# A change to a kernel

A Trainium2 kernel in raw Bass. Each change is traced through the code before it is run; then its result is given, and at the end why.

## The inputs

From the reference program:

~~~python
D_MODEL = 1024
BATCH = 1
SEQ = 256
DEPTH = 2
CTX_LEN = 256
GRID_W = 64
N_EVEN = (DEPTH + 1) // 2
N_ODD = DEPTH // 2
EPS = 1e-6
MLA_HEADS = 8
QK_NOPE = 64
QK_ROPE = 32
QK_HEAD = QK_NOPE + QK_ROPE
V_HEAD = 64
Q_LORA = 256
KV_LORA = 128
MLA_WIDTH = MLA_HEADS * V_HEAD
ROPE_BASE = 10000.0
ATTN_BLOCK = 128
S5_WIDTH = 512
S5_GROUP = 16
S5_GROUPS = S5_WIDTH // S5_GROUP
S5_STATE = 64
S5_MIN_STEP = 1e-3
S5_MAX_STEP = 1e-1
EVEN_IN = Q_LORA + KV_LORA + QK_ROPE + S5_WIDTH
EVEN_OUT = MLA_WIDTH + S5_WIDTH
HY_WIDTH = D_MODEL
FILT_EMB = 33
FILT_BANDS = (FILT_EMB - 1) // 2
FILT_HIDDEN = 64
SHORT_CONV = 3
HY_MIN_DECAY = -math.log(1e-2) / 1.5
HY_MAX_DECAY = -math.log(1e-2) / 0.3
N_EXPERTS = 64
TOP_K = 6
EXPERT_FF = 256
SHARED_FF = 256
ROUTE_SCALE = 2.5
MOE_BLOCK = 256
kernel_name = 'hybrid_mla_s5_hyena_moe_prefix_dit'
~~~

The reference program's inputs, by name, type and shape:

~~~text
x: float32 [1, 256, 1024]
c: float32 [1, 1024]
ctx: float32 [1, 256, 1024]
c_ctx: float32 [1024]
ada_w: float32 [2, 1024, 6144]
ada_b: float32 [2, 6144]
ev_w_in: float32 [1, 1024, 928]
mla_q_norm: float32 [1, 256]
mla_w_uq: float32 [1, 256, 768]
mla_kv_norm: float32 [1, 128]
mla_w_ukv: float32 [1, 128, 1024]
mla_q_qknorm: float32 [1, 96]
mla_k_qknorm: float32 [1, 96]
s5_lam_re: float32 [1, 2, 32, 64]
s5_lam_im: float32 [1, 2, 32, 64]
s5_log_step: float32 [1, 2, 32]
s5_b_re: float32 [1, 2, 32, 64, 16]
s5_b_im: float32 [1, 2, 32, 64, 16]
s5_c_re: float32 [1, 2, 32, 16, 64]
s5_c_im: float32 [1, 2, 32, 16, 64]
s5_d: float32 [1, 512]
s5_glu_w: float32 [1, 512, 512]
s5_glu_b: float32 [1, 512]
ev_w_out: float32 [1, 1024, 1024]
hy_w_in: float32 [1, 1024, 3072]
hy_conv_w: float32 [1, 3, 3072]
hy_conv_b: float32 [1, 3072]
hy_f_w1: float32 [1, 33, 64]
hy_f_b1: float32 [1, 64]
hy_f_w2: float32 [1, 64, 64]
hy_f_b2: float32 [1, 64]
hy_f_w3: float32 [1, 64, 2048]
hy_f_freq: float32 [1, 64]
hy_bias: float32 [1, 1024]
hy_w_out: float32 [1, 1024, 1024]
moe_router_w: float32 [2, 1024, 64]
moe_router_b: float32 [2, 64]
moe_w_gate: float32 [2, 64, 1024, 256]
moe_w_up: float32 [2, 64, 1024, 256]
moe_w_down: float32 [2, 64, 256, 1024]
moe_sh_gate: float32 [2, 1024, 256]
moe_sh_up: float32 [2, 1024, 256]
moe_sh_down: float32 [2, 256, 1024]
~~~

## The kernel

This version passes the check below. Parts that the changes do not touch are left out, as marked.

~~~python
import math
from contextlib import ExitStack
import numpy as np
import concourse.bass as bass
from concourse import mybir
F32 = mybir.dt.float32
U32 = mybir.dt.uint32
BF16 = mybir.dt.bfloat16
ALU = mybir.AluOpType
ACT = mybir.ActivationFunctionType
AX = mybir.AxisListType
P = 128
D = 1024
KD = D // P
L = 256
EPS = 1e-6
HEADS, NOPE, ROPE, VH = 8, 64, 32, 64
QKH = NOPE + ROPE
QL, KVL = 256, 128
G5, C5, N5 = 32, 16, 64
T5 = 8
NCH = 2 * L // T5
XCH = L // T5
NT5 = G5
GP = G5 // 2
TW = T5 * C5
UOFF = QL + KVL + ROPE
EVIN = UOFF + G5 * C5
NE, TOPK, FF = 64, 6, 256
ROUTE_SCALE = 2.5
HYW = 1024
FH, FE = 64, 33
RING = 6
S = 64
NP = NE // 2
FIRST = 4
FILL_AT = 10
CTAB_STEPS = 24
SG = 8
GD = 3
GU, HT, DN, ACC = 0, 1, 2, 4
OV_SEL, OV_INDEX, OV_TURNED, OV_HIDDEN, OV_HIDDEN_TURNED, OV_ROWS, OVD = 2, 8, 10, 11, 12, 13, 13
OVP = 6
RPT = TOPK
WEXP = KD * FF * 2 + (FF // P) * D
ADC = 512
NADC = 2 * 6 * D // ADC
TWO_PI = 2.0 * math.pi
PI_HI = 6.28125
PI_LO = TWO_PI - PI_HI
ROUND = 12582912.0
PI_SAFE = 3.1415925
def offsets(widths):
    out, at = {}, 0
    for name, width in widths:
        out[name] = (at, width)
        at += width
    return out, at
COLS, NCOLS = offsets((("ada_b", 2 * 48 * 2), ("c", KD * 2), ("qn", 2), ("kvn", 1), ("qqk", 1), ("kqk", 1),
# ... lines 60 to 63 left out
CST, NCST = offsets((("ident", P), ("cos", L), ("sin", L), ("swap", QKH), ("eye16", C5), ("pick", 2 * HEADS - 1), ("fold", 2)))
MCST, NMCST = offsets((("tri", P), ("iota", S), ("iota_more", L - S), ("tok", 2), ("row", 2), ("beyond", 1)))
HCST, NHCST = offsets((("fc", 2 * L), ("fs", 2 * L), ("ic", 2 * L), ("is", 2 * L), ("decay", 2 * HYW), ("zemb", L)))
class Chain:
    def __init__(self, eng, semaphore, sem):
        self.eng, self.own, self.sem, self.n, self.counts = eng, semaphore, sem, 0, {}
    def __call__(self, ins):
        self.n += 1
        ins.then_inc(self.own, 1)
        self.eng.wait_ge(self.own, self.n)
    def then(self, ins, name):
        self.counts[name] = self.counts.get(name, 0) + 1
        ins.then_inc(self.sem(name), 1)
        self.eng.wait_ge(self.sem(name), self.counts[name])
def program(nc, A):
    with ExitStack() as ctx:
        sems = {}
        def sem(name):
            if name not in sems:
                sems[name] = ctx.enter_context(nc.semaphore(name))
            return sems[name]
        NAR = 53120
        ar = ctx.enter_context(nc.sbuf_tensor("arena", [P, NAR], F32))
        ps = ctx.enter_context(nc.psum_tensor("ps", [P, 8, 512], F32))
        scr = {n: nc.dram_tensor(n, sh, F32, kind="Internal").ap()
# ... lines 89 to 91 left out
        def region(width):
            a = top[0]
            top[0] += width
            assert top[0] <= NAR, top
            return a
        def at(a, width, rows=P):
            return ar[0:rows, a:a + width]
# ... lines 99 to 104 left out
        def cst(name, rows=P):
            a, w = CST[name]
            return at(r_cst + a, w, rows)
        def col(name, i=0, n=1, rows=P):
            return at(r_cols + COLS[name][0] + i, n, rows)
        def tiles(a, k, n, rows=P):
            return at(a, k * n, rows).rearrange("p (k t) -> p k t", k=k)
# ... lines 112 to 141 left out
        U = tiles(rf, G5, NCH)
# ... lines 143 to 162 left out
        def s5(name):
            a, w = S5P[name]
            v = at(rh + a, w)
            return v if w == NT5 else v.rearrange("p (t c) -> p t c", c=C5)
        def sm(i, n=1):
            return at(ri + NT5 * i, NT5 * n)
# ... lines 169 to 181 left out
        sgs, hTs = at(m3, 2 * L), tiles(m3 + 2 * L, 2, L)
# ... lines 183 to 187 left out
        selg = at(m2 + 2 * D, 2 * SG * S).bitcast(BF16).rearrange("p (b t e s) -> p b t e s", b=2, t=2, e=SG)
# ... lines 189 to 192 left out
        wtab = at(r_tab + 6 * NE, NP)
        tokf = at(r_tab + 6 * NE + NP, NP)
        idx = at(r_tab + 6 * NE + 2 * NP, NP).bitcast(U32)
# ... lines 196 to 199 left out
        rtb = m1 + 4 * WEXP
        rw = tiles(rtb + 24 * NE, KD, NE)
        NR = 4
        rparts = at(rtb + 16 * NE, NE * NR).bitcast(BF16).rearrange("p (t e c) -> p t e c", t=2, c=NR)
        def mcst(name, i=0, n=None):
            a, w = MCST[name]
            return at(r_mc + a + i, w if n is None else n)
        def gate_up(slot, k):
            return wring[:, slot, k * 2 * FF:(k + 1) * 2 * FF]
        def w_down(slot, f, c):
            a = 2 * KD * FF + f * D + c * 512
            return wring[:, slot, a:a + 512]
        def slot_of(e):
            return e % RING
        def w_landed(li, e):
            return 16 * (li * len(range(slot_of(e), NE, RING)) + e // RING + 1)
        def acc(k):
            return ps[:, ACC + k // 2, (k % 2) * L:(k % 2 + 1) * L]
        def overflow(li, eng, body):
            r = eng.value_load(flags[:, li:li + 1], min_val=0, max_val=L)
            for s in range(1, L // S):
                with eng.If(r > s * S):
                    with eng.Fori(0, NE) as i:
                        body(s, i)
                eng.nop()
# ... lines 225 to 233 left out
        HR, HS = tiles(ff0 + 10240, 2, HYW), tiles(ff0 + 12288, 2, HYW)
# ... lines 235 to 241 left out
        YR, YS = tiles(ff0 + 6144, 2, HYW), tiles(ff0 + 8192, 2, HYW)
        ytmp = tiles(ff0 + 4096, 2, HYW)
        assert hsc + 1040 <= NAR, hsc
        def hcst(name, k=2, rows=P):
            a, w = HCST[name]
            v = at(hc0 + a, w, rows)
            return v if k == 1 else v.rearrange("p (k t) -> p k t", k=k)
        def scol(li, j, k, m=0):
            return mod[:, li, j, k, m:m + 1]
        score_bank = (0, 1, 5)
        def turn_bank(i):
            return 7 if i < FILL_AT - 1 else 6 if i < FILL_AT + HEADS - 2 else 1
        def ada_chunk(pe, i, halves):
            for half in halves:
                pe.wait_ge(sem(f"ada_in{half}"), 16 * (i - FIRST + 1))
                if half == 0:
                    pe.wait_ge(sem("adrow_ready"), i)
                    pe.wait_ge(sem("modc_ready"), i - FIRST)
                for k in range(4):
                    last = pe.matmul(ps[32 * k:32 * k + 2, 7, :], sc[:, 4 * half + k], ada_half[:, half, k], start=half == 0, stop=half == 1)
                last.then_inc(sem("ada_used" if half == 0 else "ada_mm"), 1)
        def ada_turn(pe, i):
            pe.wait_ge(sem("adrow_ready"), i + 1)
            for j in range(4):
                last = pe.matmul(ps[:, turn_bank(i), 2 * j:2 * j + 2], adline[:, j * P:(j + 1) * P], cst("fold"), start=True, stop=True)
            last.then_inc(sem("ada_turned"), 1)
        def ada_evict(act, f, ch, i):
            act.wait_ge(sem("ada_mm"), i + 1)
            act.wait_ge(sem("ada_turned"), i)
            ch.then(f(adline, ps[:, 7, :], ACT.Copy), "adrow_ready")
        def ada_copy(act, f, ch, i):
            act.wait_ge(sem("ada_turned"), i + 1)
            ch.then(f(modc[:, 4 * i:4 * i + 4].rearrange("p c m -> p (c m)"), ps[:, turn_bank(i), 0:8], ACT.Copy), "modc_ready")
        def turned(act, f, ch, n):
            h, t = n // 2, n % 2
            act.wait_ge(sem("pT_mm"), n + 1)
            if h >= 2:
                act.wait_ge(sem("pv_mm"), h - 1)
            ch.then(f(pT[:, h % 2, :, t * P:(t + 1) * P], ps[:, 2 + n % 2, :].rearrange("p (k q) -> p k q", k=4), ACT.Copy), "pT_ready")
        def attend_out(dve, ch, h):
            dve.wait_ge(sem("pv_mm"), h + 1)
            rows = slice((h % 2) * VH, (h % 2 + 1) * VH)
            ch.then(dve.tensor_copy(att[rows, h // 2], ps[rows, 4, 0:L]), "att_ready")
        block = ctx.enter_context(nc.Block())
        @block.sync
        def _(sp):
            def load(dst, src, name, n=16):
                sp.dma_start(dst, src).then_inc(sem(name), 16)
            def ada_load(i):
                for half in range(2):
                    if i == FIRST:
                        sp.wait_ge(sem("ada_mm"), 3)
                    elif half == 0:
                        sp.wait_ge(sem("ada_used"), i - FIRST)
                    else:
                        sp.wait_ge(sem("ada_mm"), i)
                    load(ada_half[:, half], A["ada_w"][i][:, 4 * half:4 * half + 4], f"ada_in{half}")
            load(at(r_cols, NCOLS), A["cols"], "small_in")
# ... lines 300 to 308 left out
            ada_load(FIRST)
            sp.wait_ge(sem("u_evicted"), 4)
            load(scr["u_scr"].rearrange("(i p) t c -> p i (t c)", p=P), u_sb.rearrange("p i t c -> p i (t c)"), "uscr_out")
            sp.wait_ge(sem("uscr_out"), 16)
            for t in range(T5):
                load(U[t * C5:(t + 1) * C5], scr["u_scr"][:, t].rearrange("(g p) c -> p g c", p=C5), "U_in")
            for i in range(FIRST + 1, FILL_AT + HEADS):
                ada_load(i)
            sp.wait_ge(sem("pv_mm"), HEADS)
            load(w_out, A["ev_w_out"], "wout_in")
            load(glu_w, A["glu_w"], "glu_in")
            ada_load(FILL_AT + HEADS)
            sp.wait_ge(sem("kk_ready"), 2)
            load(scr["k_scr"], kk.rearrange("p g j c -> p g (j c)"), "kscr_out")
            sp.wait_ge(sem("kscr_out"), 16)
            for t in range(T5):
                for g2 in range(2):
                    load(toep[t * C5:(t + 1) * C5].rearrange("p (g b) m -> p g b m", b=2)[:, :, g2],
                         scr["k_scr"][g2 * C5:(g2 + 1) * C5, :, (T5 - 1 - t) * C5:(2 * T5 - 1 - t) * C5], "toep_in")
            for i in range(FILL_AT + HEADS + 1, NADC):
                ada_load(i)
            def moe_loads(li):
                sp.wait_ge(sem("x_mixed"), li + 1)
                load(rw, A["router_w"][li], "rw_in")
                load(at(rtb, NE), A["router_b"][li:li + 1].broadcast_to([P, NE]), "rw_in")
                load(at(r_mc, NMCST), A["mcst"], "rw_in")
                load(wring[:, 5], A["w_shared"][li], "w_shared")
                for e in range(4):
                    load(wring[:, e], A["w_experts"][li, e], f"w_slot{e}")
                sp.wait_ge(sem("hrow_ready"), 4 * (li + 1))
                load(scr["h_scr"].rearrange("(t p) n -> p t n", p=P), xg[:, 0:2], "hscr_out")
                sp.wait_ge(sem("idx_ready"), li + 1)
                load(wring[:, 4], A["w_experts"][li, 4], "w_slot4")
                sp.wait_ge(sem("sh_down"), li + 1)
                load(wring[:, 5], A["w_experts"][li, 5], "w_slot5")
                for e in range(RING, NE):
                    sp.wait_ge(sem("dn_mm"), li * NP + (e - RING) // 2 + 1)
                    load(wring[:, slot_of(e)], A["w_experts"][li, e], f"w_slot{slot_of(e)}")
                sp.wait_ge(sem("dn_mm"), (li + 1) * NP)
                def more(s, i):
                    sp.wait_ge(sem(f"ov_d{li}"), i * OVD + OVD * NE * (s - 1) + 1)
                    sp.dma_start(wring[:, 0], A["w_experts"][li, i]).then_inc(sem(f"ov_w{li}"), 16)
                overflow(li, sp, more)
            moe_loads(0)
            sp.wait_ge(sem("moe_x"), 1)
            for i in range(6):
                if i >= 3:
                    sp.wait_ge(sem("hy_proj"), i - 2)
                load(hyw[:, i % 3], A["hy_w_in"][i], f"hyw_in{i % 3}")
                if i == 0:
# ... lines 359 to 361 left out
                    load(f_w3, A["f_w3"], "fw_in")
            sp.wait_ge(sem("hy_proj"), 6)
            load(hyo, A["hy_w_out"], "hyo_in")
            moe_loads(1)
            sp.wait_ge(sem("moe_x"), 2)
            load(A["out"], xT, "out_done")
            sp.wait_ge(sem("out_done"), 16)
        @block.gpsimd
        def _(pool):
# ... lines 371 to 381 left out
            for k in range(NCH):
                a = k % 2 if k < NCH // 2 else 2 + k - NCH // 2
                b = (k + 1) % 2 if k + 1 < NCH // 2 else 2 + k + 1 - NCH // 2
                ins = pool.tensor_tensor(t1, A8, st[:, a], ALU.mult)
                ch(ins)
                ch(pool.tensor_tensor(t2, B8, st[:, a, ::-1], ALU.mult))
                ch(pool.tensor_tensor(t1, t1, est[:, k], ALU.add))
                ch(pool.tensor_tensor(st[:, b], t1, t2, ALU.add))
            pool.wait_ge(sem("ctab_ready"), 1)
            ch.then(pool.tensor_copy(stb, st[:, 1 + XCH:1:-1].rearrange("p s r (g d) -> p s r g d", d=2)[:, :, :, :, 1]), "scan_done")
            def moe_pool(li):
                def gather(out, index, name):
                    pool.indirect_dma_start(out, None, scr["h_scr"], bass.IndirectOffsetOnAxis(index, 0), bounds_check=L - 1,
                                            oob_is_err=False).then_inc(sem(name), 16)
                def stand(name, count):
                    pool.wait_ge(sem(name), count)
                    ch.then(pool.tensor_tensor(pads, ones[:, 0:1], ones[:, 0:1], ALU.add), "stood")
                pool.wait_ge(sem("hscr_out"), 16 * (li + 1))
                stand("idx_ready", li + 1)
                for n in range(NP):
                    if n >= GD:
                        stand("tx_mm", li * NP + n - GD + 1)
                    gather(xg[:, n % GD], idx[:, n:n + 1], f"gath{n % GD}")
                def more(s, i):
                    pool.wait_ge(sem(f"ov_d{li}"), i * OVD + OVD * NE * (s - 1) + OV_INDEX)
                    pool.wait_ge(sem(f"ov_t{li}"), i + NE * (s - 1) + 1)
                    pool.tensor_tensor(ov_pad, ones[:, 0:1], ones[:, 0:1], ALU.add).then_inc(sem(f"ov_t{li}"), 1)
                    gather(xg[0:S, 0], ib[:, 0:1], f"ov_q{li}")
                pool.memset(ov_pad, 0.0).then_inc(sem(f"ov_t{li}"), 1)
                overflow(li, pool, more)
            pads, ov_pad = at(r_pad, 1), at(r_pad + 1, 1)
            moe_pool(0)
            moe_pool(1)
        @block.tensor
        def _(pe):
            def mm(out, lhsT, rhs, start, stop, skip=False):
                return pe.matmul(out, lhsT, rhs, start=start, stop=stop, skip_group_check=skip)
            def sum_squares(src, bank, n):
                for k in range(KD):
                    last = mm(ps[:, bank, 0:n], ones, src[:, k], k == 0, k == KD - 1)
                return last
            def chunk_kernels(half):
                if half == 0:
                    pe.wait_ge(sem("ctab_ready"), 1)
                    pe.wait_ge(sem("pT_ready"), 2 * HEADS)
                    pe.wait_ge(sem("att_ready"), HEADS)
                else:
                    pe.wait_ge(sem("kk_ready"), 1)
                for t in range(16 * half, 16 * half + 16):
                    g, d = t // 2, t % 2
                    bank, off = 3 + (t % 16) // 4, (t % 4) * TW
                    o = ps[0:2 * C5, bank, off:off + TW]
                    j0 = 0 if d == 0 else 1
                    mm(o, bdr[:, t], ctr[:, g, d, j0:j0 + T5].rearrange("p j c -> p (j c)"), True, False)
                    last = mm(o, bdi[:, t], ctn[:, g, d, j0:j0 + T5].rearrange("p j c -> p (j c)"), False, True)
                last.then_inc(sem("kk_mm"), 1)
            def b_matrices(q):
                pe.wait_ge(sem("bt_ready"), q + 1)
                for r in range(2):
                    for hb in range(2):
                        n = 4 * q + 2 * r + hb
                        if n >= 2:
                            pe.wait_ge(sem("bm_evicted"), n - 1)
                        for t in range(4):
                            last = pe.transpose(ps[:, 2 * (n % 2), t * P:(t + 1) * P], bt[:, q % 2, r, hb * 4 + t], ident)
                        last.then_inc(sem("bt_turned"), 1)
            def first_turn(i):
                pe.wait_ge(sem("adrow_ready"), i + 1)
                for j in range(4):
                    last = mm(ps[:, 3, 8 * i + 2 * j:8 * i + 2 * j + 2], adrow[:, i % 2, j * P:(j + 1) * P], cst("fold"), True, True)
                last.then_inc(sem("ada_turned"), 1)
# ... lines 453 to 479 left out
            def proj_u(i):
                for k in range(KD):
                    last = mm(ps[:, 3 + i, :], w_in[:, k, UOFF + i * P:UOFF + (i + 1) * P], hT[:, k], k == 0, k == KD - 1)
                last.then_inc(sem("proj_mm"), 1)
# ... lines 484 to 489 left out
            pe.wait_ge(sem("squared"), 4)
            mm(ps[:, 1, :], ones, sql[:, 1], True, True).then_inc(sem("norm_mm"), 1)
            b_matrices(0)
            proj_u(2)
# ... lines 494 to 508 left out
            for h in range(HEADS):
                if h >= 3:
                    pe.wait_ge(sem("kh_evicted"), h - 2)
                mm(ps[0:NOPE, h % 3, :], w_ukv[:, h * P:h * P + NOPE], kvl, True, True).then_inc(sem("head_mm"), 1)
            for t in range(4):
                pe.wait_ge(sem("qh_evicted"), t + 1)
                mm(ps[:, 3 + t, :], kvl[:, t * P:(t + 1) * P],
                   w_ukv.rearrange("p (h n) -> p h n", h=HEADS)[:, :, NOPE:P], True, True).then_inc(sem("head_mm"), 1)
            ada_chunk(pe, 5, (0, 1))
            def pick(h):
                return at(r_cst + CST["pick"][0] + HEADS - 1 - h, HEADS, QKH)
# ... lines 520 to 533 left out
            def estimates(b):
                if b >= 4:
                    pe.wait_ge(sem("est_ready"), b - 3)
                for t in range(8):
                    tile, r = (b // 2) * 8 + t, b % 2
                    for g2 in range(2):
                        last = mm(ps[g2 * N5:(g2 + 1) * N5, 3 + b % 4, t * NCH:(t + 1) * NCH], bm[:, tile, r, g2 * N5:(g2 + 1) * N5],
                                  U[:, 2 * (tile // 2) + g2], True, True)
                last.then_inc(sem("head_mm"), 1)
# ... lines 543 to 550 left out
            def over_features(o, h, a, n):
                return mm(o, ident[0:HEADS, h:h + 1].broadcast_to([HEADS, QKH]), rkq[:, a:a + n], True, True)
# ... lines 553 to 570 left out
            for b in range(4):
                mm(ps[0:QKH, b, :], cst("swap", QKH), qh[:, 2 * b:2 * b + 2].rearrange("p h t -> p (h t)"), True, True).then_inc(sem("rot_mm"), 1)
            for b in range(4):
                if b == 3:
                    pe.wait_ge(sem("rope_done"), 1)
                mm(ps[0:QKH, (4, 5, 6, 0)[b], :], cst("swap", QKH), kh[:, 2 * b:2 * b + 2, L:2 * L], True, True).then_inc(sem("rot_mm"), 1)
            ada_turn(pe, 7)
            ada_chunk(pe, 8, (0, 1))
            pe.wait_ge(sem("rope_done"), 10)
            def scores(n):
                h, t = n // 2, n % 2
                if n >= 3:
                    pe.wait_ge(sem("exp_done"), n - 2)
                mm(ps[:, score_bank[n % 3], :], qh[:, h, t * P:(t + 1) * P], kh[:, h], True, True).then_inc(sem("scores_done"), 1)
            def attend(h):
                pe.wait_ge(sem("pT_ready"), 2 * h + 2)
                if h >= 2:
                    pe.wait_ge(sem("att_ready"), h - 1)
                o = ps[(h % 2) * VH:(h % 2 + 1) * VH, 4, 0:L]
                for k in range(4):
                    last = mm(o, vt[:, k, h * VH:(h + 1) * VH], pT[:, h % 2, k], k == 0, k == 3)
                last.then_inc(sem("pv_mm"), 1)
# ... lines 593 to 658 left out
            for j in range(KD):
                for k in range(4, KD):
                    last = mm(ps[:, j // 2, (j % 2) * L:(j % 2 + 1) * L], w_out[:, k, j * P:(j + 1) * P], zT[:, k - 4], False, k == KD - 1, skip=True)
                last.then_inc(sem("mix_mm"), 1)
            def moe_pe(li):
                def turn(out, in_, one, first):
                    return mm(out, in_, one, True, True) if first else pe.transpose(out, in_, one)
                def gate_up_half(n, k0):
                    for k in range(k0, k0 + 4):
                        for g in range(2):
                            rows = slice(g * S, (g + 1) * S)
                            last = mm(ps[rows, GU, :], xgT[:, n % 2, k, rows], gate_up(slot_of(2 * n + g), k), k == 0, k == KD - 1)
                    return last
                def turn_rows(n):
                    pe.wait_ge(sem(f"gath{n % GD}"), 16 * (li * len(range(n % GD, NP, GD)) + n // GD + 1))
                    for k in range(KD):
                        last = turn(ps[:, DN + k // 4, (k % 4) * P:(k % 4 + 1) * P], xg[:, n % GD, k * P:(k + 1) * P], ident, k == 0)
                    last.then_inc(sem("tx_mm"), 1)
                def to_tokens(n, ks):
                    for k in ks:
                        last = mm(acc(k), yb[:, k * P:(k + 1) * P], oh[:, n % 2], False, n == NP - 1, skip=True)
                    return last
                pe.wait_ge(sem("squared"), 5 + 3 * li)
                sum_squares(sqX, 4, L).then_inc(sem("norm_mm"), 1)
                pe.wait_ge(sem("moe_h"), li + 1)
                pe.wait_ge(sem("rw_in"), 48 * (li + 1))
                for t in range(2):
                    for k in range(KD):
                        last = mm(ps[:, 5, t * NE:(t + 1) * NE], hX[:, k, t * P:(t + 1) * P], rw[:, k], k == 0, k == KD - 1)
                last.then_inc(sem("logits"), 1)
                for t in range(2):
                    for c in range(2):
                        for k in range(4):
                            last = pe.transpose(ps[:, 2 * t + c, k * P:(k + 1) * P], hX[:, 4 * c + k, t * P:(t + 1) * P], ident)
                        last.then_inc(sem("hrow_mm"), 1)
                pe.wait_ge(sem("w_shared"), 16 * (li + 1))
                for c in range(4):
                    for k in range(KD):
                        last = mm(ps[:, 6 + c // 2, (c % 2) * L:(c % 2 + 1) * L], gate_up(5, k)[:, c * P:(c + 1) * P], hX[:, k], k == 0, k == KD - 1)
                    if c % 2:
                        last.then_inc(sem("sh_gu"), 1)
                pe.wait_ge(sem("route"), 2 * (li + 1))
                pe.wait_ge(sem("hrow_ready"), 4 * (li + 1))
                m0, m1_ = at(rtb + 10 * NE, NE), at(rtb + 11 * NE, NE)
                mm(ps[:, 0, 0:NE], mcst("tri"), m0, True, True)
                mm(ps[:, 0, NE:2 * NE], ones, m0, True, False)
                mm(ps[:, 0, NE:2 * NE], mcst("tri"), m1_, False, True)
                mm(ps[:, 0, 2 * NE:3 * NE], ones, m0, True, False)
                mm(ps[:, 0, 2 * NE:3 * NE], ones, m1_, False, True).then_inc(sem("pos_mm"), 1)
                for q in range(NE // SG):
                    pe.wait_ge(sem("sel_ready"), li * (NE // SG) + q + 1)
                    for e in range(SG * q, SG * q + SG):
                        rows = slice((e % 2) * S, (e % 2 + 1) * S)
                        for t in range(2):
                            last = mm(ps[rows, 1, NR * (e // 2):NR * (e // 2 + 1)], selg[:, q % 2, t, e % SG], rparts[:, t, e], t == 0, t == 1, skip=True)
                    last.then_inc(sem("tab_mm"), 1)
                pe.wait_ge(sem("sh_hidden"), li + 1)
                for k in range(KD):
                    for f in range(2):
                        last = mm(acc(k), w_down(5, f, k // 4)[:, (k % 4) * P:(k % 4 + 1) * P], hTs[:, f], k % 2 == 0 and f == 0, False, skip=True)
                last.then_inc(sem("sh_down"), 1)
                turn_rows(0)
                for n in range(NP):
                    for e in (2 * n, 2 * n + 1):
                        pe.wait_ge(sem(f"w_slot{slot_of(e)}"), w_landed(li, e))
                    pe.wait_ge(sem("xt_act"), li * NP + n + 1)
                    pe.wait_ge(sem("xt_dve"), li * NP + n + 1)
                    if n == 0:
                        pe.wait_ge(sem("idx_ready"), li + 1)
                    else:
                        pe.wait_ge(sem("h_done"), li * NP + n)
                    gate_up_half(n, 0)
                    if n >= 1:
                        pe.wait_ge(sem("y_act"), li * NP + n)
                        pe.wait_ge(sem("y_dve"), li * NP + n)
                    if n + 1 < NP:
                        turn_rows(n + 1)
                    gate_up_half(n, 4).then_inc(sem("gu_mm"), 1)
                    if n >= 1:
                        pe.wait_ge(sem("oh_ready"), li * NP + n)
                        to_tokens(n - 1, range(0, 6))
                    pe.wait_ge(sem("h_done"), li * NP + n + 1)
                    for f in range(2):
                        last = turn(ps[:, HT, f * P:(f + 1) * P], hh[:, f * P:(f + 1) * P], ident, f == 0)
# ... lines 743 to 749 left out
                    for c in range(2):
                        for f in range(2):
                            for g in range(2):
                                rows = slice(g * S, (g + 1) * S)
                                last = mm(ps[rows, DN + c, :], hT2[:, f, rows], w_down(slot_of(2 * n + g), f, c), f == 0, f == 1)
                    last.then_inc(sem("dn_mm"), 1)
                pe.wait_ge(sem("y_act"), (li + 1) * NP)
# ... lines 757 to 790 left out
            def filter_rows(t):
                for j in range(4):
                    mm(ps[:, 4 + j, :], hid[:, 1, t * P:(t + 1) * P], f_w3[:, j * 512:(j + 1) * 512], True, True).then_inc(sem("filter_mm"), 1)
            pe.wait_ge(sem("squared"), 6)
            sum_squares(sqX, 6, L).then_inc(sem("norm_mm"), 1)
            pe.wait_ge(sem("hy_h"), 1)
            for i in range(6):
# ... lines 798 to 804 left out
                if i == 0:
                    pe.wait_ge(sem("fw_in"), 64)
                    mm(ps[0:FH, 4, 0:L], f_w1, hcst("zemb", 1, FE), True, True).then_inc(sem("filter_mm"), 1)
                if i == 1:
                    pe.wait_ge(sem("hid_ready"), 1)
                    mm(ps[0:FH, 5, 0:L], f_w2, hid[:, 0], True, True).then_inc(sem("filter_mm"), 1)
                if i == 2:
                    pe.wait_ge(sem("hid_ready"), 2)
# ... lines 813 to 862 left out
        def _(act):
            ch = Chain(act, sem("act_chain"), sem)
            def f(out, in_, func, **kw):
                return act.activation(out, in_, func, **kw)
            act.wait_ge(sem("small_in"), 32)
            ch.then(f(sc, col("c", 0, 16).rearrange("p (k m) -> p k m", m=2), ACT.Silu), "sc_ready")
            def rms(bank, n, count, name, rows=P, width=D, out=None):
                act.wait_ge(sem(name), count)
                return f(out if out is not None else stx[:, 0:n], ps[0:rows, bank, 0:n], ACT.Sqrt, scale=1.0 / width, bias=at(r_eps, 1, rows))
# ... lines 872 to 899 left out
            def u_evict(i):
                act.wait_ge(sem("proj_mm"), 4 + i)
                ch.then(f(u_sb[:, i], ps[:, 3 + i, :].rearrange("p (c t) -> p t c", t=T5), ACT.Copy), "u_evicted")
            def b_evict(q):
                for n in range(4 * q, 4 * q + 4):
                    act.wait_ge(sem("bt_turned"), n + 1)
                    r, hb = n // 2 % 2, n % 2
                    ch.then(f(bm[:, 8 * q + 4 * hb:8 * q + 4 * hb + 4, r], ps[:, 2 * (n % 2), :].rearrange("p (t m) -> p t m", t=4), ACT.Copy), "bm_evicted")
# ... lines 908 to 924 left out
            def square_head(n):
                if n >= 3:
                    act.wait_ge(sem("rot_mm"), n - 2)
                src = qh[:, 2 * n:2 * n + 2].rearrange("p h t -> p (h t)") if n < 4 else kh[:, n - 4]
                ch.then(f(sqh[:, n % 3], src, ACT.Square), "sq_head")
# ... lines 930 to 981 left out
            def moe_act(li):
# ... lines 983 to 987 left out
                for n in range(4):
                    act.wait_ge(sem("hrow_mm"), 4 * li + n + 1)
                    ch.then(f(xg[:, n // 2, (n % 2) * 512:(n % 2 + 1) * 512], ps[:, n, :], ACT.Copy), "hrow_ready")
                act.wait_ge(sem("sh_gu"), 2 * li + 1)
                f(sgs, ps[:, 6, :], ACT.Silu).then_inc(sem("sh_sg"), 1)
                def turned_rows(n):
                    act.wait_ge(sem("tx_mm"), li * NP + n + 1)
                    f(xgT[:, n % 2, 0:4].rearrange("p k t -> p (k t)"), ps[:, DN, :], ACT.Copy).then_inc(sem("xt_act"), 1)
# ... lines 996 to 1005 left out
                def more(s, i):
                    act.wait_ge(sem(f"ov_p{li}"), i * OVP + OVP * NE * (s - 1) + 3)
                    f(sg[0:S], ps[0:S, GU, 0:FF], ACT.Silu).then_inc(sem(f"ov_a{li}"), 1)
# ... lines 1009 to 1041 left out
        def _(dve):
            ch = Chain(dve, sem("dve_chain"), sem)
            tt, ts, stt = dve.tensor_tensor, dve.tensor_scalar, dve.scalar_tensor_tensor
            M, AD, SU = ALU.mult, ALU.add, ALU.subtract
# ... lines 1046 to 1052 left out
            def cmul(o, a, b, t):
                ch(tt(t, a[1], b[1], M))
                ch(tt(o[0], a[0], b[0], M))
                ch(tt(o[0], o[0], t, SU))
                ch(tt(t, a[1], b[0], M))
                ch(tt(o[1], a[0], b[1], M))
                ch(tt(o[1], o[1], t, AD))
            def reduced(out, x, t, quarter):
                ch(ts(t, x, 1.0 / TWO_PI, 0.25 * quarter, M, AD))
                ch(ts(t, t, ROUND, None, AD))
                ch(ts(t, t, ROUND, None, SU))
                ch(stt(out, t, -PI_HI, x, M, AD))
                ch(stt(out, t, -PI_LO, out, M, AD))
                if quarter:
                    ch(ts(out, out, quarter * math.pi / 2, None, AD))
                ch(ts(out, out, PI_SAFE, -PI_SAFE, ALU.min, ALU.max))
# ... lines 1069 to 1080 left out
            def p_(a, b):
                return pw[:, 0, a:b], pw[:, 1, a:b]
            def pb(a, n):
                return tuple(pw[:, r, a:a + 1].broadcast_to([P, n, NT5]) for r in range(2))
# ... lines 1085 to 1106 left out
            def over(v):
                return v.rearrange("p (t c) -> p t c", c=1).broadcast_to([P, NT5, C5])
# ... lines 1109 to 1117 left out
            def inv_rms(n):
                rms_n[0] += 1
                dve.wait_ge(sem("rms_ready"), rms_n[0])
                ch(dve.reciprocal(rsx[:, 0:n], stx[:, 0:n]))
            def scaled(dst, src, r, li, m, jsh):
                ch(tt(dst, src, r.unsqueeze(1).broadcast_to([P, KD, L]), M))
                modulated(dst, li, m, jsh)
            def modulated(dst, li, m, jsh):
                for k in range(KD):
                    ch(ts(dst[:, k], dst[:, k], scol(li, jsh + 1, k, m), scol(li, jsh, k, m), M, AD))
# ... lines 1128 to 1134 left out
                    def B(r):
                        return fb[:, r].rearrange("p (g d) c -> p g d c", d=2)[:, gs, d].unsqueeze(2).broadcast_to([P, 4, T5, C5])
                    def W(r):
                        v = pw[:, r, 0:8].rearrange("p j (g d) -> p g d j", d=2)[:, gs, d]
                        v = v[:, :, ::-1] if d == 0 else v
                        return v.unsqueeze(3).broadcast_to([P, 4, T5, C5])
# ... lines 1141 to 1184 left out
                def C(v):
                    return v[:, gs, d].unsqueeze(2).broadcast_to([P, 8, 9, C5])
                def W(r):
                    v = pw[:, r, :].rearrange("p j (g d) -> p g d j", d=2)[:, :, d]
                    v = v if d == 0 else v[:, :, ::-1]
                    return v[:, gs].unsqueeze(3).broadcast_to([P, 8, 9, C5])
# ... lines 1191 to 1255 left out
            def moe_dve(li):
# ... lines 1257 to 1261 left out
                def T(i, n=1):
                    return at(rtb + NE * i, NE * n)
                ch(ts(T(2, 2), T(2, 2), 1.0, None, AD))
                ch(dve.reciprocal(T(2, 2), T(2, 2)))
                for t in range(2):
                    s_, b_, top, eq, cum = T(2 + t), T(4), at(rtb + NE * 5, 8), T(7), T(8)
                    gt, w_ = T(10 + t), T(12 + t)
                    need = at(rtb + NE * 9, 1)
                    ch(tt(b_, s_, T(0), AD))
                    ch(dve.max(top, b_))
                    ch(ts(gt, b_, top[:, TOPK - 1:TOPK], None, ALU.is_gt))
                    ch(ts(eq, b_, top[:, TOPK - 1:TOPK], None, ALU.is_equal))
                    ch(dve.tensor_reduce(need, gt, AX.X, AD))
                    ch(ts(need, need, -1.0, float(TOPK), M, AD))
# ... lines 1276 to 1282 left out
                    ch(ts(rt[:, t, :, 1], w_, need, ROUTE_SCALE, M, M))
                    ch(ts(rt[:, t, :, 0], gt, 0.0, mcst("tok", t, 1), M, AD))
                rest = T(21, 2).rearrange("p (t e) -> p t e", t=2)
                ch(dve.tensor_copy(rparts[:, :, :, 0], rt[:, :, :, 0]))
                ch(dve.tensor_copy(rparts[:, :, :, 1], rt[:, :, :, 1]))
                ch(tt(rest, rt[:, :, :, 1], rparts[:, :, :, 1], SU))
                ch(dve.tensor_copy(rparts[:, :, :, 2], rest))
                ch(tt(rest, rest, rparts[:, :, :, 2], SU))
                ch(dve.tensor_copy(rparts[:, :, :, 3], rest))
                dve.wait_ge(sem("pos_mm"), li + 1)
                for t in range(2):
                    ch(stt(pos[:, t], ps[:, 0, t * NE:(t + 1) * NE], 1.0, T(10 + t), AD, M))
                    ch(ts(pos[:, t], pos[:, t], -1.0, None, AD))
                ch(dve.tensor_reduce(at(rtb + NE * 9, 1), ps[:, 0, 2 * NE:3 * NE], AX.X, ALU.max))
                ch(dve.tensor_copy(flags[:, li:li + 1], at(rtb + NE * 9, 1, 1)))
                def one_hot(out, slots, e):
                    return tt(out, slots.unsqueeze(1).broadcast_to([P, 2, S]), pos[:, :, bass.ds(e, 1)].broadcast_to([P, 2, S]), ALU.is_equal)
                def one_hots(b, e):
                    for t in range(2):
                        ins = tt(selg[:, b, t], mcst("iota").unsqueeze(1).broadcast_to([P, SG, S]),
                                 pos[:, t, e:e + SG].unsqueeze(2).broadcast_to([P, SG, S]), ALU.is_equal)
                    ins.then_inc(sem("sel_ready"), 1)
                NG = NE // SG
                for q in range(NG):
                    if q >= 2:
                        dve.wait_ge(sem("tab_mm"), li * NG + q - 1)
                    one_hots(q % 2, q * SG)
                dve.wait_ge(sem("tab_mm"), NG * (li + 1))
                tab = ps[:, 1, 0:NR * NP].rearrange("p (e c) -> p e c", c=NR)
                tok = at(rtb + 14 * NE, NP)
                ch(ts(tok, tab[:, :, 0], 0.0, mcst("beyond"), ALU.is_equal, M))
                ch(tt(tok, tok, tab[:, :, 0], AD))
                ch(ts(idx, tok, -1.0, None, AD))
                ch(ts(tokf, tab[:, :, 0], -1.0, None, AD))
                ch(dve.tensor_copy(wtab, tab[:, :, 1]))
                ch(tt(wtab, wtab, tab[:, :, 2], AD))
                ch(tt(wtab, wtab, tab[:, :, 3], AD))
                ch.then(dve.memset(T(15), 0.0), "idx_ready")
                dve.wait_ge(sem("sh_gu"), 2 * li + 2)
                dve.wait_ge(sem("sh_sg"), li + 1)
                tt(hTs.rearrange("p f t -> p (f t)"), sgs, ps[:, 7, :], M).then_inc(sem("sh_hidden"), 1)
                def turned_rows(n):
                    dve.wait_ge(sem("tx_mm"), li * NP + n + 1)
                    dve.tensor_copy(xgT[:, n % 2, 4:8].rearrange("p k t -> p (k t)"), ps[:, DN + 1, :]).then_inc(sem("xt_dve"), 1)
                turned_rows(0)
                for n in range(NP):
                    if n >= 2:
                        dve.wait_ge(sem("sc_mm"), li * NP + n - 1)
                    ts(oh[:, n % 2], mcst("iota", 0, L), tokf[:, n:n + 1], None, ALU.is_equal).then_inc(sem("oh_ready"), 1)
                    if n + 1 < NP:
                        turned_rows(n + 1)
                    dve.wait_ge(sem("sg_ready"), li * NP + n + 1)
                    if n >= 1:
                        dve.wait_ge(sem("ht_mm"), li * NP + n)
                    stt(hh, sg, wtab[:, n:n + 1], ps[:, GU, FF:2 * FF], M, M).then_inc(sem("h_done"), 1)
                    dve.wait_ge(sem("ht_mm"), li * NP + n + 1)
                    if n >= 1:
# ... lines 1340 to 1346 left out
                def more(s, i):
                    ovd, ovp = sem(f"ov_d{li}"), sem(f"ov_p{li}")
                    base, own = NE * (s - 1), [0]
                    def oc(ins):
                        own[0] += 1
                        ins.then_inc(ovd, 1)
                        dve.wait_ge(ovd, i * OVD + OVD * base + own[0])
                    oc(one_hot(sel[:, 0], mcst("iota_more", (s - 1) * S, S), i))
                    oc(dve.tensor_copy(sel[:, 1, :, 0:2], rt[:, :, bass.ds(i, 1)].rearrange("p t e c -> p t (e c)")))
                    dve.wait_ge(ovp, i * OVP + OVP * base + 1)
                    found = ps[0:S, HT, 0:2]
                    oc(ts(ov[:, 1:2], found[:, 0:1], 0.0, mcst("beyond")[0:S], ALU.is_equal, M))
                    oc(tt(ov[:, 1:2], ov[:, 1:2], found[:, 0:1], AD))
                    oc(ts(ib[:, 0:1], ov[:, 1:2], -1.0, None, AD))
                    oc(dve.tensor_copy(ov[:, 0:1], found[:, 1:2]))
                    oc(ts(ov[:, 3:4], found[:, 0:1], -1.0, None, AD))
                    oc(dve.memset(ov[:, 2:3], 0.0))
                    oc(ts(oh[0:S, 0], mcst("iota", 0, L)[0:S], ov[:, 3:4], None, ALU.is_equal))
                    dve.wait_ge(ovp, i * OVP + OVP * base + 2)
                    oc(dve.tensor_copy(xgT[:, 0, :, 0:S].rearrange("p (h k) t -> p h k t", h=2),
# ... lines 1367 to 1382 left out
            def filter_argument(i):
                dve.wait_ge(sem("filter_mm"), i + 1)
                if i == 1:
                    dve.wait_ge(sem("hid_ready"), 1)
                a, t = at(hsc + L, L, FH), at(hsc + 2 * L, L, FH)
                ch(ts(a, ps[0:FH, 4 + i, 0:L], col("fb1" if i == 0 else "fb2", rows=FH), col("freq", rows=FH), AD, M))
                reduced(at(hsc, L, FH), a, t, 0)
                ch.then(ts(t, t, 0.0, None, M), "hid_arg")
            def filter_decay(t):
                for j in range(4):
                    dve.wait_ge(sem("filter_mm"), 2 + 4 * t + j + 1)
                    ch.then(tt(hf[:, 2 * (j // 2) + t, (j % 2) * 512:(j % 2 + 1) * 512], ps[:, 4 + j, :],
                               hcst("decay")[:, t, (j % 2) * 512:(j % 2 + 1) * 512], M), "hf_ready")
            def filter_directions():
                dve.wait_ge(sem("squared"), 7)
                dve.wait_ge(sem("filter_mm"), 10 + 1)
                ch(tt(zs, hf[:, 0:2], hf[:, 2:4], SU))
                ch(tt(hf[:, 0:2], hf[:, 0:2], hf[:, 2:4], AD))
                ch.then(dve.tensor_copy(hf[:, 2:4], zs), "hf_comb")
# ... lines 1402 to 1420 left out
            ZR = ps[:, 0:4, :].rearrange("p (m c) n -> p m (c n)", m=2)
            ZS = ps[:, 4:8, :].rearrange("p (m c) n -> p m (c n)", m=2)
# ... lines 1423 to 1438 left out
def tiles_of(w):
    k, n = w.shape
    return np.ascontiguousarray(w.reshape(k // P, P, n).transpose(1, 0, 2))
def columns(v):
    return v.reshape(-1, P).T
def constants():
    c = np.zeros((P, NCST), np.float32)
    def put(name, v):
        a, w = CST[name]
        c[:v.shape[0], a:a + w] = v
# ... lines 1449 to 1463 left out
    put("eye16", np.tile(np.eye(C5, dtype=np.float32), (2, 1)))
    put("pick", np.repeat(np.arange(2 * HEADS - 1, dtype=np.float32)[None] == HEADS - 1, P, 0))
    return c
def hyena_constants():
    c = np.zeros((P, NHCST), np.float32)
    def put(name, v):
        a, w = HCST[name]
        c[:v.shape[0], a:a + w] = v.reshape(v.shape[0], -1)
    n, k = np.arange(L, dtype=np.float64), np.arange(L) + 0.5
    w = 2 * np.pi / (2 * L) * np.outer(n, k)
    C, S = np.cos(w).astype(np.float32), np.sin(w).astype(np.float32)
# ... lines 1475 to 1477 left out
    put("is", tiles_of(np.ascontiguousarray(S.T) / np.float32(L)))
# ... lines 1479 to 1486 left out
def routing_constants():
    c = np.zeros((P, NMCST), np.float32)
    p = np.arange(P, dtype=np.float32)[:, None]
    for name, v in (("tri", np.triu(np.ones((P, P)), 1)), ("iota", p.T[:, :S]), ("iota_more", np.arange(S, L)[None]), ("tok", p + [1, 1 + P]),
                    ("row", p * RPT + [1, 1 + P * RPT]), ("beyond", p + 1e6)):
        a, w = MCST[name]
        c[:, a:a + w] = v
    return c
# ... lines 1495 to 1497 left out
    def put(name, v, rows=P):
        a, w = COLS[name]
        cols[:rows, a:a + w] = v
# ... lines 1501 to 1515 left out
    def put5(name, v):
        a, w = S5P[name]
        v = v.reshape((2, GP, 2, N5) + v.shape[3:])
        v = np.moveaxis(v, (2, 3, 1, 0), (0, 1, 2, 3))
        s5p[:, a:a + w] = v.reshape(P, w)
# ... lines 1521 to 1527 left out
    def weights(gate, up, down):
        lead = gate.shape[:-2]
        g, u = (w.reshape(lead + (KD, P, FF)) for w in (gate, up))
        d = down.reshape(lead + (FF // P, P, D))
        n = len(lead)
        gu = np.concatenate([g, u], -1)
        return np.concatenate([np.moveaxis(w, n, n + 1).reshape(lead + (P, -1)) for w in (gu, d)], -1)
# ... lines 1535 to 1547 left out
def kernel(**inputs):
    import concourse.bacc as bacc
    from concourse.bass_utils import run_bass_kernel_spmd
    nc = bacc.Bacc("TRN2", target_bir_lowering=False, num_devices=1)
    arrays = {f"in_{k}": np.ascontiguousarray(v) for k, v in laid_out(inputs).items()}
    A = {k[3:]: nc.dram_tensor(k, v.shape, mybir.dt.from_np(v.dtype), kind="ExternalInput").ap() for k, v in arrays.items()}
    A["out"] = nc.dram_tensor("out_x", (P, KD, L), F32, kind="ExternalOutput").ap()
    program(nc, A)
    r = run_bass_kernel_spmd(nc, [arrays], core_ids=[0])
    y = r.results[0]["out_x"]
    return np.ascontiguousarray(y.transpose(2, 1, 0).reshape(1, L, D))
~~~

## The check

Each version is built for the chip and then run in the instruction-level simulator with its race detector on. The run must end, and the outputs must be finite and agree with the reference within bounds. A version can fail by a data race, a semaphore race, a deadlock, NaN or inf, wrong values, a read of memory that it has not written, or a refusal by the build. The simulator fills memory that was never written with NaN and refuses most reads of bytes that still belong to an earlier tile.

## Change 1, to the kernel above

~~~diff
--- before.py
+++ after.py
@@ -337,7 +337,7 @@
                     load(wring[:, e], A["w_experts"][li, e], f"w_slot{e}")
                 sp.wait_ge(sem("hrow_ready"), 4 * (li + 1))
                 load(scr["h_scr"].rearrange("(t p) n -> p t n", p=P), xg[:, 0:2], "hscr_out")
-                sp.wait_ge(sem("idx_ready"), li + 1)
+                sp.wait_ge(sem("idx_ready"), 2 * li + 2)
                 load(wring[:, 4], A["w_experts"][li, 4], "w_slot4")
                 sp.wait_ge(sem("sh_down"), li + 1)
                 load(wring[:, 5], A["w_experts"][li, 5], "w_slot5")
@@ -397,8 +397,10 @@
                     pool.wait_ge(sem(name), count)
                     ch.then(pool.tensor_tensor(pads, ones[:, 0:1], ones[:, 0:1], ALU.add), "stood")
                 pool.wait_ge(sem("hscr_out"), 16 * (li + 1))
-                stand("idx_ready", li + 1)
+                stand("idx_ready", 2 * li + 1)
                 for n in range(NP):
+                    if n == GD - 1:
+                        stand("idx_ready", 2 * li + 2)
                     if n >= GD:
                         stand("tx_mm", li * NP + n - GD + 1)
                     gather(xg[:, n % GD], idx[:, n:n + 1], f"gath{n % GD}")
@@ -692,11 +694,23 @@
                             last = pe.transpose(ps[:, 2 * t + c, k * P:(k + 1) * P], hX[:, 4 * c + k, t * P:(t + 1) * P], ident)
                         last.then_inc(sem("hrow_mm"), 1)
                 pe.wait_ge(sem("w_shared"), 16 * (li + 1))
-                for c in range(4):
+                def shared_gate_up(c):
                     for k in range(KD):
                         last = mm(ps[:, 6 + c // 2, (c % 2) * L:(c % 2 + 1) * L], gate_up(5, k)[:, c * P:(c + 1) * P], hX[:, k], k == 0, k == KD - 1)
-                    if c % 2:
-                        last.then_inc(sem("sh_gu"), 1)
+                    return last
+                def find_tokens(q):
+                    pe.wait_ge(sem("sel_ready"), li * (NE // SG) + q + 1)
+                    for e in range(SG * q, SG * q + SG):
+                        rows = slice((e % 2) * S, (e % 2 + 1) * S)
+                        for t in range(2):
+                            last = mm(ps[rows, 2 if q == 0 else 1, NR * (e // 2):NR * (e // 2 + 1)], selg[:, q % 2, t, e % SG], rparts[:, t, e], t == 0, t == 1, skip=True)
+                    last.then_inc(sem("tab_mm"), 1)
+                def shared_down(k):
+                    for f in range(2):
+                        last = mm(acc(k), w_down(5, f, k // 4)[:, (k % 4) * P:(k % 4 + 1) * P], hTs[:, f], k % 2 == 0 and f == 0, False, skip=True)
+                    return last
+                shared_gate_up(0)
+                shared_gate_up(1).then_inc(sem("sh_gu"), 1)
                 pe.wait_ge(sem("route"), 2 * (li + 1))
                 pe.wait_ge(sem("hrow_ready"), 4 * (li + 1))
                 m0, m1_ = at(rtb + 10 * NE, NE), at(rtb + 11 * NE, NE)
@@ -705,18 +719,16 @@
                 mm(ps[:, 0, NE:2 * NE], mcst("tri"), m1_, False, True)
                 mm(ps[:, 0, 2 * NE:3 * NE], ones, m0, True, False)
                 mm(ps[:, 0, 2 * NE:3 * NE], ones, m1_, False, True).then_inc(sem("pos_mm"), 1)
-                for q in range(NE // SG):
-                    pe.wait_ge(sem("sel_ready"), li * (NE // SG) + q + 1)
-                    for e in range(SG * q, SG * q + SG):
-                        rows = slice((e % 2) * S, (e % 2 + 1) * S)
-                        for t in range(2):
-                            last = mm(ps[rows, 1, NR * (e // 2):NR * (e // 2 + 1)], selg[:, q % 2, t, e % SG], rparts[:, t, e], t == 0, t == 1, skip=True)
-                    last.then_inc(sem("tab_mm"), 1)
+                shared_gate_up(2)
+                find_tokens(0)
+                shared_gate_up(3).then_inc(sem("sh_gu"), 1)
+                find_tokens(1)
                 pe.wait_ge(sem("sh_hidden"), li + 1)
-                for k in range(KD):
-                    for f in range(2):
-                        last = mm(acc(k), w_down(5, f, k // 4)[:, (k % 4) * P:(k % 4 + 1) * P], hTs[:, f], k % 2 == 0 and f == 0, False, skip=True)
-                last.then_inc(sem("sh_down"), 1)
+                for q in range(2, NE // SG):
+                    find_tokens(q)
+                    shared_down(q - 2)
+                shared_down(6)
+                shared_down(7).then_inc(sem("sh_down"), 1)
                 turn_rows(0)
                 for n in range(NP):
                     for e in (2 * n, 2 * n + 1):
@@ -724,7 +736,7 @@
                     pe.wait_ge(sem("xt_act"), li * NP + n + 1)
                     pe.wait_ge(sem("xt_dve"), li * NP + n + 1)
                     if n == 0:
-                        pe.wait_ge(sem("idx_ready"), li + 1)
+                        pe.wait_ge(sem("idx_ready"), 2 * li + 2)
                     else:
                         pe.wait_ge(sem("h_done"), li * NP + n)
                     gate_up_half(n, 0)
@@ -1302,25 +1314,30 @@
                         ins = tt(selg[:, b, t], mcst("iota").unsqueeze(1).broadcast_to([P, SG, S]),
                                  pos[:, t, e:e + SG].unsqueeze(2).broadcast_to([P, SG, S]), ALU.is_equal)
                     ins.then_inc(sem("sel_ready"), 1)
+                def tables(a, n, done):
+                    tab = ps[:, 2 if a == 0 else 1, NR * a:NR * (a + n)].rearrange("p (e c) -> p e c", c=NR)
+                    tok = at(rtb + 14 * NE, n)
+                    ch(ts(tok, tab[:, :, 0], 0.0, mcst("beyond"), ALU.is_equal, M))
+                    ch(tt(tok, tok, tab[:, :, 0], AD))
+                    ch(ts(idx[:, a:a + n], tok, -1.0, None, AD))
+                    ch(ts(tokf[:, a:a + n], tab[:, :, 0], -1.0, None, AD))
+                    ch(dve.tensor_copy(wtab[:, a:a + n], tab[:, :, 1]))
+                    ch(tt(wtab[:, a:a + n], wtab[:, a:a + n], tab[:, :, 2], AD))
+                    ch.then(tt(wtab[:, a:a + n], wtab[:, a:a + n], tab[:, :, 3], AD), done)
                 NG = NE // SG
-                for q in range(NG):
-                    if q >= 2:
-                        dve.wait_ge(sem("tab_mm"), li * NG + q - 1)
-                    one_hots(q % 2, q * SG)
-                dve.wait_ge(sem("tab_mm"), NG * (li + 1))
-                tab = ps[:, 1, 0:NR * NP].rearrange("p (e c) -> p e c", c=NR)
-                tok = at(rtb + 14 * NE, NP)
-                ch(ts(tok, tab[:, :, 0], 0.0, mcst("beyond"), ALU.is_equal, M))
-                ch(tt(tok, tok, tab[:, :, 0], AD))
-                ch(ts(idx, tok, -1.0, None, AD))
-                ch(ts(tokf, tab[:, :, 0], -1.0, None, AD))
-                ch(dve.tensor_copy(wtab, tab[:, :, 1]))
-                ch(tt(wtab, wtab, tab[:, :, 2], AD))
-                ch(tt(wtab, wtab, tab[:, :, 3], AD))
-                ch.then(dve.memset(T(15), 0.0), "idx_ready")
+                one_hots(0, 0)
+                one_hots(1, SG)
+                dve.wait_ge(sem("tab_mm"), NG * li + 1)
+                tables(0, SG // 2, "idx_ready")
+                one_hots(0, 2 * SG)
                 dve.wait_ge(sem("sh_gu"), 2 * li + 2)
                 dve.wait_ge(sem("sh_sg"), li + 1)
                 tt(hTs.rearrange("p f t -> p (f t)"), sgs, ps[:, 7, :], M).then_inc(sem("sh_hidden"), 1)
+                for q in range(3, NG):
+                    dve.wait_ge(sem("tab_mm"), li * NG + q - 1)
+                    one_hots(q % 2, q * SG)
+                dve.wait_ge(sem("tab_mm"), NG * (li + 1))
+                tables(SG // 2, NP - SG // 2, "idx_ready")
                 def turned_rows(n):
                     dve.wait_ge(sem("tx_mm"), li * NP + n + 1)
                     dve.tensor_copy(xgT[:, n % 2, 4:8].rearrange("p k t -> p (k t)"), ps[:, DN + 1, :]).then_inc(sem("xt_dve"), 1)
~~~

### Trace

1. The diff, hunk by hunk.
 - sync: the wait before the load of `wring[:, 4]` becomes `idx_ready >= 2*li+2`.
 - pool: the first stand becomes `2*li+1`, with a second stand at n = 2 for `2*li+2`. It touches `xg`, `idx` and "stood".
 - PE helpers: `shared_gate_up`, `find_tokens` (bank 2 for q = 0, otherwise 1) and `shared_down`.
 - PE order: gate/up c = 2, 3 moves after `pos_mm`, and token finding interleaves with the shared products in banks 1, 2 and 4 to 7.
 - PE, n = 0: the wait becomes `idx_ready >= 2*li+2`.
 - DVE: `tables` runs twice, for columns 0..3 and 4..31. The `hTs` product moves between one-hots, and `memset(T(15))` goes.

2. `idx_ready` counts. The only printed increments are the two `tables(..., "idx_ready")` calls per layer through `ch.then`: values 1, 2 for li = 0 and 3, 4 for li = 1. Sync waits for 2 and 4, PE for 2 and 4, pool for 1, 2 and 3, 4. All increments come from DVE, each followed by its own wait. `Chain.counts` persists across layers, so its number agrees. "stood" gains one increment per layer, counted by the same chain.

3. Can the order deadlock? PE issues gate/up 0 and 1 (`sh_gu` 1), waits for `route`, then raises `pos_mm`. DVE then issues one-hots 0 and 1 (`sel_ready` 1, 2) and waits for `tab_mm` 1. PE runs gate/up 2, `find_tokens(0)` (`tab_mm` 1), gate/up 3 (`sh_gu` 2) and `find_tokens(1)` on `sel_ready` 2. DVE does the first tables, one-hots 2, then waits for `sh_gu` 2 and `sh_sg` 1. The latter needs only `sh_gu` 1 and the ACT row copies, whose transposes precede this. `sh_hidden` follows and PE resumes at q = 2 with `sel_ready` 3 already present. No printed wait of the route phase names the second `sh_gu`. No cycle is found.

4. `selg` reuse. Slot 0 for q = 2 is written after `tab_mm >= NG*li+1`, so q = 0 has been read. The loop has q = 3 wait for 2, q = 5 for 4, and q = 7 for 6; each names the previous user of slot q % 2. For li = 1 the base is 8: waits are 9, 10, ... 14, and the final one is 16. The count closes every reuse.

5. Is bank 2 free for the first table? Rows were transposed there and ACT copies them out. PE waits for `hrow_ready >= 4*(li+1)` before `pos_mm`, hence before `find_tokens(0)`. The next PE write there is `turn_rows(0)`, which waits for `gath0`. That gather follows pool's stand on `idx_ready 2*li+1`, raised by the last instruction of `tables(0, 4)`. DVE has therefore finished reading bank 2. PE working in banks 7 and 1 while DVE reads bank 2 is a different bank, which the Trainium skill's PSUM page gives as the safe separation.

6. Bank 1. e = 8..63 writes columns 16..127. Tables call two reads `NR*4:NR*32` = 16:128. Call one reads bank 2 columns 0:16, written by e = 0..7. Both 64-row halves are covered by even and odd experts. Each two-matmul group closes before the next `start` in its quadrants, so clearing bits does not damage finished data, as the PSUM page states. DVE reads bank 1 only after the eighth `tab_mm`; PE next writes HT = 1 after `h_done`, later on DVE.

7. Banks 4 to 7. Does `shared_down` overwrite live gate/up results? It begins after `sh_hidden`, which follows ACT's read of bank 6 (`sh_sg`) and is itself the completion of DVE's read of bank 7. Calls are k = 0..5 for q = 2..7, then 6 and 7, in the old order. Start falls on even k with f = 0; odd k overwrites columns whose bits are clear and f = 1 adds. Interposed matmuls use bank 1, so those bits are untouched. In bank 7, c = 3's start clears bits after c = 2 is complete; its data stays.

8. Early gathers. With n = 0 and 1 issued after the first `tables` call, which bytes do they touch? They write `xg[:, 0]` and `xg[:, 1]`; pool first waits for `hscr_out`, so the outgoing DMA has read both. Could those slots overlap `selg`? The old one-hots were not ordered after `hscr_out`, so in a passing kernel `selg` cannot cover them. `selg` is `m2 + 2*D`, 1024 words, which fits slot 2 if `xg` starts at `m2` (its definition is left out). Gather n = 2 now stands on `2*li+2`, after all eight `tab_mm`. The index columns used, 0 and 1, are final; DVE writes only columns 4..31 concurrently.

9. Slot 4 of `wring` shares `rtb`, where `rw`, `rparts` and `tok` live. Its load waits for the second `idx_ready`, after PE's last `rparts` read and DVE's last `tok` use. Removing the `T(15)` memset removes only the former signal carrier as far as printed lines show; nothing printed reads `T(15)`. The new carrier is the last `wtab` addition, after completed chained work, so all tables are ready.

10. Moved accesses. Gate/up 2 and 3 now read `hX` and slot 5 after `pos_mm`, beside DVE writing `selg`. Slot 5 is reloaded only after `sh_down`. The address of `hX` is left out, so overlap with `selg` cannot be decided; nothing printed shows one. `hTs` is written while `pos`, `rt` and `rparts` are live: `rparts` is in slot 4's area, and `pos` and `rt` had to outlive `hTs` anyway for overflow. The write still waits for `sh_gu 2*li+2`.

11. ACT may now fill `xgT` from `tx_mm` while DVE runs the second tables. PE reached `turn_rows(0)` after its last `selg` read and after `shared_down(7)`. DVE reads bank 1 and the `r_tab` and `rtb` areas, ACT bank 2. GU = 0 is written only after the second `idx_ready`, long after DVE's `pos` and maximum reads.

12. DVE dependencies inside `tables`: every step is followed by a wait on its own completion, including the last through `ch.then`. Slices of 4 and 28 columns match their outputs. Operands remain one PSUM input at a time, so the VectorE rule on two PSUM inputs is kept.

13. No fault follows from the printed lines. The riskiest new access is the early gather into `xg` while selection still runs; the stand at `n == GD - 1` protects slot 2, and `hscr_out` protects slots 0 and 1. The remaining doubt is the unseen placement of `hX`. The forecast is a pass.

Verdict before the run: it passes the check (chance of passing: 87 in 100).

### Result

The version passed the check. It also gave the right result on a Trainium2 chip.

## Why change 1 passed

A near version failed with a data race:

~~~text
PsumBankConflict: PSUM bank conflict (core 0): PE WRITE(ps) and the earlier DVE READ(ps) both use PSUM bank 1, partitions 0-31, and nothing orders them: the earlier instruction is DVE instruction #387 and engine PE is only synchronized with DVE instructions through #386.
[cut]
~~~

From that version to this one:

~~~diff
--- before.py
+++ after.py
@@ -400,5 +400,5 @@
                 stand("idx_ready", 2 * li + 1)
                 for n in range(NP):
-                    if n == SG // 2:
+                    if n == GD - 1:
                         stand("idx_ready", 2 * li + 2)
                     if n >= GD:
@@ -704,5 +704,5 @@
                         rows = slice((e % 2) * S, (e % 2 + 1) * S)
                         for t in range(2):
-                            last = mm(ps[rows, 1, NR * (e // 2):NR * (e // 2 + 1)], selg[:, q % 2, t, e % SG], rparts[:, t, e], t == 0, t == 1, skip=True)
+                            last = mm(ps[rows, 2 if q == 0 else 1, NR * (e // 2):NR * (e // 2 + 1)], selg[:, q % 2, t, e % SG], rparts[:, t, e], t == 0, t == 1, skip=True)
                     last.then_inc(sem("tab_mm"), 1)
                 def shared_down(k):
@@ -1316,5 +1316,5 @@
                     ins.then_inc(sem("sel_ready"), 1)
                 def tables(a, n, done):
-                    tab = ps[:, 1, NR * a:NR * (a + n)].rearrange("p (e c) -> p e c", c=NR)
+                    tab = ps[:, 2 if a == 0 else 1, NR * a:NR * (a + n)].rearrange("p (e c) -> p e c", c=NR)
                     tok = at(rtb + 14 * NE, n)
                     ch(ts(tok, tab[:, :, 0], 0.0, mcst("beyond"), ALU.is_equal, M))
~~~

The delicate place is the first `tables` call, which DVE now runs while PE is still finding tokens. PE enters `find_tokens(1)` on `sel_ready` at `li * 8 + 2`. DVE raises that count in `one_hots(1, SG)`, before it waits for the first `tab_mm` and reads the table. No wait holds PE's q = 1 matmuls until that read ends.

The near version wrote q = 0 and q = 1 to bank 1 and read the first table there. Its message says a PE write and DVE instruction #387 share bank 1, partitions 0-31, with PE synchronized only through #386. Likely #386 carries that `sel_ready` increment, #387 is the first `ts` of `tables`, and the write is in `find_tokens(1)`. Their columns differ, 16 to 31 against 0 to 15, but the message and the skill's PSUM page both judge by bank and partition group.

Here `2 if q == 0 else 1` in the write, matched by `2 if a == 0 else 1` in the read, separates them. Bank 2 was emptied before (`hrow_ready`) and is next written by `turn_rows(0)`, behind a gather that stands on the first `idx_ready`. The second call reads bank 1 after all eight `tab_mm`. The near version on a chip: not run.

The trace in hindsight. The forecast was right. Step 5 decided it: PE may work in bank 1 while DVE reads bank 2, and the gather behind `idx_ready` keeps `turn_rows(0)` off bank 2. Step 6 closed bank 1 with the eighth `tab_mm`. The last step ranked the early gather as riskiest; the near version's message concerns the bank split instead. Step 8 rested on the unseen start of `xg`, step 9 on the unseen start of `wring`, and step 10 on the unseen places of `hX` and of the tables beside `hTs`. The pass settles, for this run, that no overlap there causes a reported race or a wrong result.

To carry over. When a PSUM result is read in parts while TensorE goes on producing the rest, check that the part being read lies in another bank or quadrant than the matmuls which the already raised semaphore lets through; disjoint columns of one bank and quadrant are not enough.
